# A change to a kernel

A Trainium2 kernel in Tile. Each change is traced through the code before it is run; then its result is given, and at the end why.

## The inputs

From the reference program:

~~~python
D_MODEL = 1024
BATCH = 1
SEQ = 256
DEPTH = 1
HEAD_DIM = 64
N_HEADS = D_MODEL // HEAD_DIM
N_DIFF_HEADS = N_HEADS // 4
DIFF_WIDTH = N_DIFF_HEADS * 2 * HEAD_DIM
N_MOBA_HEADS = N_HEADS // 2
MOBA_WIDTH = N_MOBA_HEADS * HEAD_DIM
MIX_WIDTH = DIFF_WIDTH + MOBA_WIDTH
ROT_DIM = HEAD_DIM // 4
ROPE_THETA = 500000.0
MOBA_BLOCK = 256
MOBA_TOPK = 3
MOBA_Q_CHUNK = 32
DIFF_Q_BLOCK = 128
D_FF = -(-8 * D_MODEL // (3 * 256)) * 256
ALPHA = (2.0 * DEPTH) ** 0.25
BETA = (8.0 * DEPTH) ** -0.25
LN_EPS = 1e-5
kernel_name = "hymba_diffattn_moba_deepnorm"
_drawn_inputs = setup_inputs
def setup_inputs(seed: int = 0) -> dict:
    key = jax.random.key(seed)
    ks = jax.random.split(key, 12)
    L, D = DEPTH, D_MODEL
    x = jax.random.normal(ks[0], (BATCH, SEQ, D), jnp.float32)
    w_in = jax.random.normal(ks[1], (L, D, 3 * MIX_WIDTH), jnp.float32) * D ** -0.5
    col = jnp.arange(3 * MIX_WIDTH)
    is_v = ((col >= 2 * DIFF_WIDTH) & (col < 3 * DIFF_WIDTH)) | (col >= 3 * DIFF_WIDTH + 2 * MOBA_WIDTH)
    w_in = w_in * jnp.where(is_v, BETA, 1.0).astype(jnp.float32)
    diff_lambda = jax.random.normal(ks[2], (L, 4, HEAD_DIM), jnp.float32) * 0.1
    diff_subln_g = 1.0 + 0.02 * jax.random.normal(ks[3], (L, 2 * HEAD_DIM), jnp.float32)
    w_o = jax.random.normal(ks[4], (L, MIX_WIDTH, D), jnp.float32) * MIX_WIDTH ** -0.5 * BETA
    ln1_g = 1.0 + 0.02 * jax.random.normal(ks[5], (L, D), jnp.float32)
    ln1_b = 0.02 * jax.random.normal(ks[6], (L, D), jnp.float32)
    w_ffn_in = jax.random.normal(ks[7], (L, D, 2 * D_FF), jnp.float32) * D ** -0.5 * BETA
    w_ffn_out = jax.random.normal(ks[8], (L, D_FF, D), jnp.float32) * D_FF ** -0.5 * BETA
    ln2_g = 1.0 + 0.02 * jax.random.normal(ks[9], (L, D), jnp.float32)
    ln2_b = 0.02 * jax.random.normal(ks[10], (L, D), jnp.float32)
    return {"x": x, "w_in": w_in, "diff_lambda": diff_lambda, "diff_subln_g": diff_subln_g,
            "w_o": w_o, "ln1_g": ln1_g, "ln1_b": ln1_b, "w_ffn_in": w_ffn_in,
            "w_ffn_out": w_ffn_out, "ln2_g": ln2_g, "ln2_b": ln2_b}
def setup_inputs(seed=0):
    import zlib
    import numpy as np
    out = dict(_drawn_inputs(seed))
    spreads = {}
    factors = {'diff_subln_g': 22.985, 'ln1_g': 2.687, 'ln1_b': 2.731, 'ln2_g': 8.261, 'ln2_b': 8.34}
    for name, (base, spread) in spreads.items():
        noise = np.random.default_rng([zlib.crc32(name.encode()), seed]).standard_normal(out[name].shape)
        drawn = base * np.exp(spread * noise) if base else spread * noise
        out[name] = __import__('jax').numpy.asarray(drawn.astype(out[name].dtype))
    for name, factor in factors.items():
        out[name] = (out[name] * factor).astype(out[name].dtype)
    return out
~~~

## The kernel

This version passes the check below.

~~~python
import math
from contextlib import ExitStack
import numpy as np
import concourse.bass as bass
import concourse.tile as tile
from concourse import mybir
from concourse.masks import make_identity
from concourse._compat import with_exitstack
F32 = mybir.dt.float32
F32R = mybir.dt.float32r
BF16 = mybir.dt.bfloat16
AF = mybir.ActivationFunctionType
ALU = mybir.AluOpType
P = 128
S = 256
D = 1024
KT = D // P
DFF = 2816
NF = DFF // P
NCH = DFF // 256
HD = 64
HALF = 8
NEG = -3.0e38
ALPHA = 2.0 ** 0.25
LAMBDA0 = 0.8 - 0.6 * math.exp(-0.3 * 0)
EPS = 1e-5
WARM = 7
LOAD_PIECES = {1: 4, 2: 4, 3: 4, 4: 4, 5: 4, 6: 2, 7: 2}
SPLIT_PIECES = {16: 4, 17: 4, 18: 4, 19: 4}
FIN0, FIN1, FIN2, FIN3 = (20, 26), (4, 7), 31, 20
SCORES0, SCORES1 = (15, 28), (5, 11)
COMBINE, DIFF_PT = 12, (22, 25, 28, 31)
SEVEN = (2, 3, 4, 6, 7)
SWAP = [(i + HALF) % 16 if i < 16 else i for i in range(32)]
@with_exitstack
def hybrid_layer_kernel(ctx, tc, xT, xr, w_in, w_o, w_f1, w_f2, cols, rows, lamb, rot, tri, out):
    nc = tc.nc
    const = ctx.enter_context(tc.tile_pool(name="const", bufs=1))
    wraw = ctx.enter_context(tc.tile_pool(name="wraw", bufs=4))
    whi = ctx.enter_context(tc.tile_pool(name="whi", bufs=4))
    wlo = ctx.enter_context(tc.tile_pool(name="wlo", bufs=4))
    small = ctx.enter_context(tc.tile_pool(name="small", bufs=2))
    psA = ctx.enter_context(tc.tile_pool(name="psA", bufs=4, space=bass.MemoryType.PSUM))
    psB = ctx.enter_context(tc.tile_pool(name="psB", bufs=4, space=bass.MemoryType.PSUM))
    units = []
    for c in range(6):
        for h in range(2):
            units.append(w_in[c, :, 4 * h : 4 * h + 4, :])
    for u in range(4):
        units.append(w_o[u])
    for c in range(NCH):
        for h in range(2):
            units.append(w_f1[c, :, 4 * h : 4 * h + 4, :])
    for u in range(NCH):
        units.append(w_f2[u])
    NU = len(units)
    raw, hi, lo = {}, {}, {}
    state = {"load": 0, "split": 0}
    def load_unit(u, pieces=1):
        t = wraw.tile([P, 4, 512], F32, tag="raw", name=f"raw{u}")
        if u - (NU - NCH) in SEVEN:
            for a, b, w in ((3, 1, 1), (0, 0, 1), (1, 2, 2)):
                nc.sync.dma_start(t[:, a : a + w, :], units[u][:, b : b + w, :])
            raw[u] = t
            return
        n = 4 // pieces
        for i in range(pieces):
            d = nc.sync.dma_start(t[:, i * n : (i + 1) * n, :], units[u][:, i * n : (i + 1) * n, :])
            if u < 8:
                tc.keep_in_program_order(d)
        raw[u] = t
    def split(u, r, s):
        h, l = hi[u][:, s, :], lo[u][:, s, :]
        if u < 8:
            src = r[:, s, :].rearrange("p i (h t d) -> p i t h d", t=2, d=32)
            h, l = (v.rearrange("p i (t h d) -> p i t h d", t=2, d=32) for v in (h, l))
        else:
            src = r[:, s, :]
        nc.scalar.copy(h, src)
        nc.vector.tensor_sub(l, src, h.bitcast(F32))
    def split_gen(u, pieces):
        h = whi.tile([P, 4, 512], F32R, tag="hi", name=f"hi{u}")
        l = wlo.tile([P, 4, 512], F32R, tag="lo", name=f"lo{u}")
        n = 4 // pieces
        r = raw.pop(u)
        hi[u], lo[u] = h, l
        for i in range(pieces):
            s = slice(i * n, (i + 1) * n)
            split(u, r, s)
            yield
    def split_unit(u, pieces=1):
        for _ in split_gen(u, pieces):
            pass
    def spread(units_, pieces, steps):
        gens = [(u, p) for u in units_ for p in range(pieces)]
        live = {}
        def emit(u):
            if u not in live:
                live[u] = split_gen(u, pieces)
                state["split"] = u + 1
            next(live[u])
        hooks = {}
        for i, (u, p) in enumerate(gens):
            hooks.setdefault(i * steps // len(gens), []).append(lambda u=u: emit(u))
        return hooks
    def ahead(u, loads=4, splits=2):
        while state["load"] <= min(u + loads, NU - 1):
            n = state["load"]
            load_unit(n, LOAD_PIECES.get(n, 1))
            state["load"] += 1
        while state["split"] <= min(u + splits, NU - 1):
            n = state["split"]
            split_unit(n, SPLIT_PIECES.get(n, 2))
            state["split"] += 1
    def mm3(ps, sh, sl, mh, ml, first, last):
        nc.tensor.matmul(ps, sh, mh, start=first, stop=False)
        nc.tensor.matmul(ps, sh, ml, start=False, stop=False)
        nc.tensor.matmul(ps, sl, mh, start=False, stop=last)
    warm = const.tile([P, 512], BF16, name="warm")
    nc.vector.memset(warm, 0.0)
    tbl = const.tile([P, 2], F32, name="tbl")
    nc.vector.memset(tbl, 0.0)
    nc.scalar.activation(tbl[:, 1:2], tbl[:, 0:1], AF.Exp)
    wps = psB.tile([P, 512], F32, tag="b", name="wps")
    for i in range(WARM):
        nc.tensor.matmul(wps, warm[:, :P], warm, start=True, stop=True)
    mp = ctx.enter_context(ExitStack())
    mpool = mp.enter_context(tc.tile_pool(name="mpool", bufs=1))
    mixh = mpool.tile([P, 8, S], F32R, name="mixh")
    mixl = mpool.tile([P, 8, S], F32R, name="mixl")
    x_sb = mpool.tile([P, 2, D], F32, name="x_sb")
    axT = ctx.enter_context(ExitStack())
    xpool = axT.enter_context(tc.tile_pool(name="xpool", bufs=1))
    xTr = wraw.tile([P, KT, S], F32, tag="raw", name="xTr")
    xTh = xpool.tile([P, KT, S], F32R, name="xTh")
    xTl = xpool.tile([P, KT, S], F32R, name="xTl")
    raw[0] = wraw.tile([P, 4, 512], F32, tag="raw", name="raw0")
    hi[0] = whi.tile([P, 4, 512], F32R, tag="hi", name="hi0")
    lo[0] = wlo.tile([P, 4, 512], F32R, tag="lo", name="lo0")
    pin = tc.keep_in_program_order
    raw[1] = wraw.tile([P, 4, 512], F32, tag="raw", name="raw1")
    def load_x(a, b):
        pin(nc.sync.dma_start(xTr[:, a:b, :], xT[:, a:b, :]))
    def load_w(k):
        d = nc.sync.dma_start(raw[k // 4][:, k % 4, :], units[k // 4][:, k % 4, :])
        if k:
            pin(d)
    def split_x(a, b, copy=nc.scalar.copy):
        s = slice(a, b)
        copy(xTh[:, s, :], xTr[:, s, :])
        nc.vector.tensor_sub(xTl[:, s, :], xTr[:, s, :], xTh[:, s, :].bitcast(F32))
    load_w(0)
    load_x(0, 1)
    load_x(1, 2)
    load_w(1)
    load_x(2, 3)
    load_w(2)
    load_x(3, 4)
    load_w(3)
    load_x(4, 6)
    load_w(4)
    load_w(5)
    load_x(6, 8)
    load_w(6)
    load_w(7)
    for i in range(4):
        h, l, src = (v[:, i, :].rearrange(e + " -> p t h d", t=2, d=32) for v, e in
                     ((hi[0], "p (t h d)"), (lo[0], "p (t h d)"), (raw[0], "p (h t d)")))
        nc.scalar.copy(h, src)
        split_x(i, i + 1, nc.vector.tensor_copy if i == 0 else nc.scalar.copy)
        nc.vector.tensor_sub(l, src, h.bitcast(F32))
    split_x(4, 6)
    split_x(6, 8)
    state["load"] = 2
    state["split"] = 1
    cs_sb = const.tile([P, 2, S], F32, name="cs_sb")
    mask = const.tile([P, S], F32, name="mask")
    nc.gpsimd.memset(cs_sb[:, 0, :], 1.0)
    nc.gpsimd.memset(cs_sb[:, 1, :], 0.0)
    nc.gpsimd.memset(mask[:, :P], 0.0)
    cols_sb = const.tile([P, 1], F32, name="cols_sb")
    lam_in = const.tile([P, 4, HD], F32, name="lam_in")
    ahead(0, loads=3, splits=-1)
    for h in range(0, P, 32):
        tc.keep_in_program_order(nc.sync.dma_start(cs_sb[h : h + 2 * HALF, :, :], rot))
    tc.keep_in_program_order(nc.sync.dma_start(mask[:, P:], tri))
    ahead(0, splits=-1)
    tc.keep_in_program_order(nc.sync.dma_start(cols_sb, cols))
    tc.keep_in_program_order(nc.sync.dma_start(lam_in, bass.AP(tensor=lamb.tensor, offset=lamb.offset, ap=[[0, P], [HD, 4], [1, HD]])))
    ident = const.tile([P, P], F32, name="ident")
    make_identity(nc, ident)
    mhalf = const.tile([P, 8], F32, name="mhalf")
    nc.gpsimd.memset(mhalf, -0.5)
    apool = axT.enter_context(tc.tile_pool(name="apool", bufs=1))
    V = [apool.tile([P, 2, 512], F32, name=f"V{i}") for i in range(2)]
    QH, QL, SH, QA = {}, {}, {}, {}
    def qk_tiles(c, part):
        QH[c, part] = apool.tile([P, 2, S], F32R, tag=f"h{c % 2}{part}", name=f"h{c}_{part}")
        QL[c, part] = apool.tile([P, 2, S], F32R, tag=f"l{c % 2}{part}", name=f"l{c}_{part}")
    epool = axT.enter_context(tc.tile_pool(name="epool", bufs=1))
    rpool = axT.enter_context(tc.tile_pool(name="rpool", bufs=3))
    cos2 = cs_sb[:, 0:1, :].to_broadcast([P, 2, S])
    sin2 = cs_sb[:, 1:2, :].to_broadcast([P, 2, S])
    def rope(c, bs, ps):
        m = bs.stop - bs.start
        if bs.start == 0:
            qk_tiles(c, 0)
            SH[c] = rpool.tile([P, 2, S], F32, tag="sh", name=f"sh{c}", bufs=2)
            QA[c] = rpool.tile([P, 2, S], F32, tag="qk", name=f"a{c}", bufs=2)
        sh, a, h, l = SH[c][:, bs, :], QA[c][:, bs, :], QH[c, 0][:, bs, :], QL[c, 0][:, bs, :]
        nc.vector.stream_shuffle(sh, ps, SWAP)
        nc.vector.tensor_mul(a, ps, cos2[:, :m, :])
        nc.vector.tensor_mul(sh, sh, sin2[:, :m, :])
        def finish():
            nc.vector.tensor_add(a, a, sh)
            nc.scalar.copy(h, a)
            nc.vector.tensor_sub(l, a, h.bitcast(F32))
        return finish
    def plain(c, bs, ps):
        if bs.start == 0:
            qk_tiles(c, 1)
        h, l = QH[c, 1][:, bs, :], QL[c, 1][:, bs, :]
        nc.scalar.copy(h, ps)
        nc.vector.tensor_sub(l, ps, h.bitcast(F32))
    E0, E1, negm, ls, rl = {}, {}, {}, {}, {}
    behind = {}
    def run(*fs):
        with tc.issue_after(behind["ins"]) if behind else ExitStack():
            for f in fs:
                f()
    def alloc_group(g):
        E0[g] = epool.tile([P, 8, P], F32, tag=f"E0", name=f"E0{g}", bufs=1)
        E1[g] = epool.tile([P, 8, S], F32, tag=f"E1", name=f"E1{g}", bufs=1)
        negm[g] = small.tile([P, 2, 8], F32, tag="negm", name=f"negm{g}")
        ls[g] = small.tile([P, 2, 8], F32, tag="ls", name=f"ls{g}")
        rl[g] = small.tile([P, 2, 8], F32, tag="rl", name=f"rl{g}")
    def scores(g, b):
        cq, ck = 2 * g, 2 * g + 1
        pr = [psB.tile([P, 3 * P], F32, tag="b", name=f"s{g}_{b}_{s}") for s in range(4)]
        terms = [(A, B, part) for A, B in ((QH, QH), (QL, QH), (QH, QL)) for part in range(2)]
        for q, o, n in ((slice(P, S), 0, S), (slice(0, P), S, P)):
            for m, (A, B, part) in enumerate(terms):
                for s in range(4):
                    r = slice(32 * s, 32 * s + 32)
                    nc.tensor.matmul(pr[s][:, o : o + n], A[cq, part][r, b, q], B[ck, part][r, b, :n],
                                     start=m == 0, stop=m == len(terms) - 1)
        for s in range(4):
            u = 4 * b + s
            for i, (e, p, m) in enumerate(((E0[g][:, u, :], pr[s][:, S:], mask[:, P:]), (E1[g][:, u, :], pr[s][:, :S], mask))):
                behind["ins"] = nc.vector.tensor_tensor_reduce(
                    out=e, in0=p, in1=m, scale=-0.125, scalar=3.4e38, op0=ALU.add, op1=ALU.min,
                    accum_out=negm[g][:, i, u : u + 1]).ins
                nc.scalar.activation(e, e, AF.Exp, bias=negm[g][:, i, u : u + 1], scale=-1.0,
                                     accum_out=ls[g][:, i, u : u + 1])
    def pt_transposes(name, e0, e1):
        ps = psB.tile([P, 3, P], F32, tag="b", name="pp" + name)
        nc.tensor.transpose(ps[:, 0, :], e0, ident)
        nc.tensor.transpose(ps[:, 1, :], e1[:, :P], ident)
        nc.tensor.transpose(ps[:, 2, :], e1[:, P:], ident)
        pt = rpool.tile([P, 3, P], F32, tag="pt", name="pt" + name, bufs=6)
        nc.scalar.copy(pt, ps)
        return pt
    PT = {}
    def diff_combine():
        sc = small.tile([P, 2, 4], F32, tag="sc", name="sc")
        nc.vector.reciprocal(rl[0], ls[0])
        nc.vector.tensor_mul(sc, ls[0][:, :, 0::2], rl[0][:, :, 1::2])
        nc.vector.tensor_scalar(sc, sc, nlam, None, op0=ALU.mult)
        for h in range(4):
            for i, E in enumerate((E0[0], E1[0])):
                nc.vector.scalar_tensor_tensor(E[:, 2 * h, :], E[:, 2 * h + 1, :], sc[:, i, h : h + 1], E[:, 2 * h, :],
                                               op0=ALU.mult, op1=ALU.add)
    def diff_pt(h):
        PT[0, h] = pt_transposes(f"d{h}", E0[0][:, 2 * h, :], E1[0][:, 2 * h, :])
    def diff_pv():
        pv = [psB.tile([P, 4, P], F32, tag="b", name=f"dpv{i}") for i in range(2)]
        for h in range(4):
            vh = slice(h * P, (h + 1) * P)
            nc.tensor.matmul(pv[0][:, h, :], PT[0, h][:, 0, :], V[0][:, 0, vh], start=True, stop=True)
        for h in range(4):
            vh = slice(h * P, (h + 1) * P)
            nc.tensor.matmul(pv[1][:, h, :], PT[0, h][:, 1, :], V[0][:, 0, vh], start=True, stop=False)
            nc.tensor.matmul(pv[1][:, h, :], PT[0, h][:, 2, :], V[0][:, 1, vh], start=False, stop=True)
        od = []
        for i in range(2):
            r0 = rl[0][:, i, 0::2]
            ss = small.tile([P, 4], F32, tag="ss", name=f"ss{i}")
            sq = small.tile([P, P], F32, tag="sq", name=f"sq{i}", bufs=1)
            o = rpool.tile([P, 4, P], F32, tag="qk", name=f"od{i}", bufs=2)
            nc.vector.tensor_mul(o, pv[i], r0[:, :, None].to_broadcast([P, 4, P]))
            for h in range(4):
                nc.scalar.activation(sq, o[:, h, :], AF.Square, accum_out=ss[:, h : h + 1])
            f = small.tile([P, 4], F32, tag="ff", name=f"ff{i}")
            nc.vector.tensor_scalar(ss, ss, 1.0 / P, EPS, op0=ALU.mult, op1=ALU.add)
            nc.gpsimd.tensor_tensor(f, ss, mhalf[:, :4], op=ALU.pow)
            nc.vector.tensor_mul(o, o, f[:, :, None].to_broadcast([P, 4, P]))
            od.append(o)
        return od
    def diff_mix(i, o):
        ps = psB.tile([P, 4, P], F32, tag="b", name=f"dm{i}")
        for h in range(4):
            nc.tensor.transpose(ps[:, h, :], o[:, h, :], ident)
        q = slice(i * P, (i + 1) * P)
        nc.scalar.activation(mixh[:, 0:4, q], ps, AF.Copy, scale=gsub)
        nc.vector.scalar_tensor_tensor(mixl[:, 0:4, q], ps, gsub, mixh[:, 0:4, q].bitcast(F32),
                                       op0=ALU.mult, op1=ALU.subtract)
    def moba_norm(u):
        nc.vector.tensor_scalar(E0[1][:, u, :], E0[1][:, u, :], rl[1][:, 0, u : u + 1], None, op0=ALU.mult)
        nc.scalar.activation(E1[1][:, u, :], E1[1][:, u, :], AF.Copy, scale=rl[1][:, 1, u : u + 1])
    def moba_pt(u):
        PT[1, u] = pt_transposes(f"m{u}", E0[1][:, u, :], E1[1][:, u, :])
    def moba_pv(j):
        ps = psB.tile([P, S], F32, tag="b", name=f"mpv{j}")
        for s in range(2):
            u = 2 * j + s
            r = slice(64 * s, 64 * s + 64)
            vh = slice(u * HD, (u + 1) * HD)
            pt = PT[1, u].rearrange("p a b -> p (a b)")
            nc.tensor.matmul(ps[r, :], V[1][:, 0, vh], pt[:, :S], start=True, stop=False)
            nc.tensor.matmul(ps[r, P:], V[1][:, 1, vh], pt[:, S:], start=False, stop=True)
        nc.scalar.copy(mixh[:, 4 + j, :], ps)
        nc.vector.tensor_sub(mixl[:, 4 + j, :], ps, mixh[:, 4 + j, :].bitcast(F32))
    def lambda_prep():
        pr = const.tile([P, 2, HD], F32, name="lpr")
        sm = const.tile([P, 2], F32, name="lsm")
        nl = const.tile([P, 1], F32, name="nlam")
        nc.vector.tensor_mul(pr, lam_in[:, 0::2, :], lam_in[:, 1::2, :])
        nc.vector.tensor_reduce(sm, pr, axis=mybir.AxisListType.X, op=ALU.add)
        nc.scalar.activation(sm, sm, AF.Exp)
        nc.vector.tensor_sub(nl, sm[:, 1:2], sm[:, 0:1])
        nc.vector.tensor_scalar(nl, nl, -LAMBDA0, None, op0=ALU.add)
        gs = const.tile([P, 1], F32, name="gsub")
        nc.vector.tensor_scalar(gs, cols_sb[:, 0:1], 1.0 - LAMBDA0, None, op0=ALU.mult)
        return nl, gs
    def proj_tok(ps, c, t, k):
        u, i = 2 * c + k // 4, k % 4
        ts_ = slice(t * P, (t + 1) * P)
        mm3(ps, xTh[:, k, ts_], xTl[:, k, ts_], hi[u][:, i, :], lo[u][:, i, :], k == 0, k == KT - 1)
    def proj_qkT(c, side):
        pool, tag = (psB, "b") if c == 1 else (psA, "acc")
        pss = [pool.tile([P, 2, S], F32, tag=tag, name=f"pj{c}_{b}") for b in range(4 if c < 2 else 2)]
        kb = {0: 1, 1: 4}.get(c, KT)
        order = [(j, k0 + k) for k0 in range(0, KT, kb) for j in range(4) for k in range(kb)]
        fin = []
        ahead(2 * c, splits=-1)
        bg = spread([1] + [2] if c == 0 else [3, 4, 5] if c == 1 else [2 * c + 2, 2 * c + 3], 4, 28)
        for n, (j, k) in enumerate(order):
            if n == 16:
                ahead(2 * c + 1, splits=-1)
            for f in side.get(n, []) + bg.get(n, []):
                run(f)
            u, i = 2 * c + k // 4, k % 4
            ws = slice(j * P, (j + 1) * P)
            ps = pss[j][:, 0, :] if c < 2 else pss[j // 2][:, j % 2, :]
            mm3(ps, hi[u][:, i, ws], lo[u][:, i, ws], xTh[:, k, :], xTl[:, k, :], k == 0, k == KT - 1)
            if k == KT - 1 and c < 2:
                done = [j] if c else list(range(4)) if j == 3 else []
                for jj in done:
                    bs, p1 = slice(jj % 2, jj % 2 + 1), pss[jj][:, 0:1, :]
                    if jj < 2:
                        fin.append(rope(c, bs, p1))
                    else:
                        plain(c, bs, p1)
            elif k == KT - 1 and j == 1:
                run(lambda: side.setdefault((FIN2, FIN3)[c - 2], []).append(rope(c, slice(0, 2), pss[0])))
            elif k == KT - 1 and j == 3:
                run(lambda: plain(c, slice(0, 2), pss[1]))
        return fin
    def proj_v(c, side):
        pss = [psA.tile([P, 512], F32, tag="acc", name=f"pj{c}_{t}") for t in range(2)]
        ahead(2 * c, splits=-1)
        bg = spread([2 * c + 2, 2 * c + 3], 4, 14)
        for n, (t, k) in enumerate((t, k) for t in range(2) for k in range(KT)):
            if n == 8:
                ahead(2 * c + 1, splits=-1)
            for f in side.get(n, []) + bg.get(n, []):
                run(f)
            proj_tok(pss[t], c, t, k)
            if k == KT - 1:
                nc.scalar.copy(V[c - 4][:, t, :], pss[t])
    fin = proj_qkT(0, {})
    nlam, gsub = lambda_prep()
    fin = proj_qkT(1, {FIN0[i]: [f] for i, f in enumerate(fin)})
    tc.keep_in_program_order(nc.sync.dma_start(x_sb, xr.rearrange("(t p) d -> p t d", p=P)))
    alloc_group(0)
    sc = {FIN1[i]: [f] for i, f in enumerate(fin)}
    for b in range(2):
        sc.setdefault(SCORES0[b], []).append(lambda b=b: scores(0, b))
    proj_qkT(2, sc)
    sc = {COMBINE: [diff_combine]}
    for h in range(4):
        sc.setdefault(DIFF_PT[h], []).append(lambda h=h: diff_pt(h))
    proj_qkT(3, sc)
    alloc_group(1)
    proj_v(4, {SCORES1[b]: [lambda b=b: scores(1, b)] for b in range(2)})
    od = {}
    def run_diff_pv():
        od["o"] = diff_pv()
    def norm1():
        nc.vector.reciprocal(rl[1], ls[1])
    sd = {4: [run_diff_pv], 5: [norm1] + [lambda u=u: moba_norm(u) for u in range(8)],
          12: [lambda: diff_mix(0, od["o"][0])], 14: [lambda: diff_mix(1, od["o"][1])]}
    for n, u in enumerate(range(6)):
        sd.setdefault(8 + n, []).append(lambda u=u: moba_pt(u))
    proj_v(5, sd)
    acc = [[psA.tile([P, 512], F32, tag="acc", name=f"wo{t}_{n}") for n in range(2)] for t in range(2)]
    def wo(t, n, half):
        u = 12 + 2 * half + n
        ts_ = slice(t * P, (t + 1) * P)
        for i in range(4):
            e = 4 * half + i
            mm3(acc[t][n], mixh[:, e, ts_], mixl[:, e, ts_], hi[u][:, i, :], lo[u][:, i, :], e == 0, e == 7)
    ahead(12, splits=3)
    wo(0, 0, 0)
    moba_pv(0)
    moba_pt(6)
    moba_pt(7)
    moba_pv(1)
    wo(0, 1, 0)
    moba_pv(2)
    moba_pv(3)
    axT.close()
    lnp = ctx.enter_context(tc.tile_pool(name="lnp", bufs=1, side="right"))
    xp = ExitStack()
    x1T = xp.enter_context(tc.tile_pool(name="xp", bufs=1, side="right")).tile([P, KT, 2, S], F32R, name="x1T")
    x1T_h, x1T_l = x1T[:, :, 0, :], x1T[:, :, 1, :]
    x1 = lnp.tile([P, 2, D], F32, name="x1")
    z = mpool.tile([P, 2, D], F32, name="z")
    def load_rows(i):
        t = lnp.tile([P, 2, D], F32, tag="rows", name=f"rows{i}")
        nc.gpsimd.dma_start(t, bass.AP(tensor=rows.tensor, offset=rows.offset + 2 * i * D, ap=[[0, P], [D, 2], [1, D]]))
        return t
    rows1 = load_rows(0)
    st = {}
    def ln_part(name, t, n, res, ps):
        if n == 0:
            st[name, t] = small.tile([P, 4, 6], F32, tag="st", name=f"st{name}{t}")
        s = slice(n * 512, (n + 1) * 512)
        nc.vector.scalar_tensor_tensor(z[:, t, s], res[:, t, s], ALPHA, ps, op0=ALU.mult, op1=ALU.add)
        nc.vector.bn_stats(st[name, t][:, n, :], z[:, t, s])
    def ln_stats(name, t):
        mv = small.tile([P, 2], F32, tag="mv", name=f"mv{name}{t}")
        rs = small.tile([P, 1], F32, tag="rs", name=f"rs{name}{t}")
        n = 4 if (name, t) == ("f", 1) else 2
        nc.vector.bn_aggr(mv, st[name, t][:, :n, :].rearrange("p a b -> p (a b)"))
        nc.vector.tensor_scalar(rs, mv[:, 1:2], EPS, None, op0=ALU.add)
        nc.gpsimd.tensor_tensor(rs, rs, mhalf[:, :1], op=ALU.pow)
        return mv, rs
    def ln1_apply(t, mv, rs):
        for n in range(2):
            s = slice(n * 512, (n + 1) * 512)
            nc.vector.scalar_tensor_tensor(x1[:, t, s], z[:, t, s], mv[:, 0:1], rows1[:, 0, s],
                                           op0=ALU.subtract, op1=ALU.mult)
            nc.vector.scalar_tensor_tensor(x1[:, t, s], x1[:, t, s], rs, rows1[:, 1, s],
                                           op0=ALU.mult, op1=ALU.add)
    def ln1_T(t, half):
        pt = psB.tile([P, 4, P], F32, tag="b", name=f"xt{t}_{half}")
        ts_ = slice(t * P, (t + 1) * P)
        ks = slice(4 * half, 4 * half + 4)
        for i in range(4):
            k = 4 * half + i
            nc.tensor.transpose(pt[:, i, :], x1[:, t, k * P : (k + 1) * P], ident)
        nc.scalar.copy(x1T_h[:, ks, ts_], pt)
        nc.vector.tensor_sub(x1T_l[:, ks, ts_], pt, x1T_h[:, ks, ts_].bitcast(F32))
    wo(1, 0, 0)
    ahead(12)
    wo(0, 0, 1)
    ln_part("a", 0, 0, x_sb, acc[0][0])
    wo(0, 1, 1)
    ln_part("a", 0, 1, x_sb, acc[0][1])
    mvr = ln_stats("a", 0)
    ln1_apply(0, *mvr)
    wo(1, 1, 0)
    ahead(13)
    wo(1, 0, 1)
    ln_part("a", 1, 0, x_sb, acc[1][0])
    ln1_T(0, 0)
    ln1_T(0, 1)
    ahead(14)
    wo(1, 1, 1)
    ln_part("a", 1, 1, x_sb, acc[1][1])
    mvr = ln_stats("a", 1)
    ln1_apply(1, *mvr)
    ahead(15)
    mp.close()
    hp = ctx.enter_context(tc.tile_pool(name="hp", bufs=1))
    hTh, hTl = {}, {}
    for c in range(NCH):
        shape = [P, 7, P] if c in SEVEN else [P, 2, S]
        hTh[c] = hp.tile(shape, F32R, name=f"hTh{c}")
        hTl[c] = hp.tile(shape, F32R, name=f"hTl{c}")
    f1x = ExitStack()
    hq = f1x.enter_context(tc.tile_pool(name="hq", bufs=2))
    rpool2 = f1x.enter_context(tc.tile_pool(name="rpool2", bufs=2))
    rows2 = load_rows(1)
    def glu_store(c, sl, h):
        nc.scalar.copy(hTh[c][sl], h)
        nc.vector.tensor_sub(hTl[c][sl], h, hTh[c][sl].bitcast(F32))
    def ffn_rows(c, t, mid=()):
        ps = psB.tile([P, 512], F32, tag="b", name=f"fr{c}_{t}")
        ts_ = slice(t * P, (t + 1) * P)
        for k in range(KT):
            if k == 4:
                for f in mid:
                    f()
            u, i = 16 + 2 * c + k // 4, k % 4
            mm3(ps, x1T_h[:, k, ts_], x1T_l[:, k, ts_], hi[u][:, i, :], lo[u][:, i, :], k == 0, k == KT - 1)
        sg = rpool2.tile([P, 256], F32, tag="v0", name=f"sgr{c}_{t}")
        nc.scalar.activation(sg, ps[:, :256], AF.Silu)
        h = rpool2.tile([P, 256], F32, tag="v1", name=f"hr{c}_{t}")
        nc.vector.tensor_mul(h, sg, ps[:, 256:])
        return h
    def ffn_rows_T(c, t, h):
        pt = psB.tile([P, 2, P], F32, tag="b", name=f"ht{c}_{t}")
        for i in range(2):
            nc.tensor.transpose(pt[:, i, :], h[:, i * P : (i + 1) * P], ident)
        glu_store(c, (slice(None), slice(0, 2), slice(t * P, (t + 1) * P)), pt)
    def ffn_cols(c, j):
        parts = []
        for g, pool, tag in ((0, psA, "acc"), (1, psB, "b")):
            ps = pool.tile([P, 2, S], F32, tag=tag, name=f"fc{c}_{j}_{g}")
            for k in range(KT):
                u, i = 16 + 2 * c + k // 4, k % 4
                ws = slice(g * 256 + j * P, g * 256 + (j + 1) * P)
                nc.tensor.matmul(ps, hi[u][:, i, ws], x1T[:, k], start=k == 0, stop=False)
                nc.tensor.matmul(ps[:, 0, :], lo[u][:, i, ws], x1T[:, k, 0, :], start=False, stop=k == KT - 1)
            v = rpool2.tile([P, 256], F32, tag=f"v{g}", name=f"v{c}_{j}_{g}")
            nc.scalar.copy(v, ps[:, 1, :])
            nc.vector.tensor_add(v, v, ps[:, 0, :])
            parts.append(v)
        gate, up = parts
        nc.scalar.activation(gate, gate, AF.Silu)
        if c not in SEVEN:
            nc.vector.tensor_mul(up, up, gate)
            glu_store(c, (slice(None), j, slice(None)), up)
            return
        if j == 0:
            HQ[c] = hq.tile([P, 8, P], F32, tag="hq", name=f"hq{c}")
        q = HQ[c]
        tiles = lambda v: v.rearrange("p (t n) -> p t n", t=2)
        nc.vector.tensor_mul(q[:, 0:8:7, :] if j == 0 else q[:, 1:3, :], tiles(up), tiles(gate))
        if j == 0:
            nc.vector.tensor_sub(q[:, 6, :], q[:, 0, :], q[:, 7, :])
            return
        nc.vector.tensor_sub(q[:, 4, :], q[:, 7, :], q[:, 2, :])
        nc.vector.tensor_sub(q[:, 5, :], q[:, 4, :], q[:, 0, :])
        nc.vector.tensor_add(q[:, 3, :], q[:, 1, :], q[:, 5, :])
        glu_store(c, slice(None), q[:, 0:7, :])
    HQ = {}
    h00 = ffn_rows(0, 0)
    ahead(17)
    h10 = ffn_rows(1, 0, (lambda: ln1_T(1, 0), lambda: ln1_T(1, 1)))
    ffn_rows_T(0, 0, h00)
    h01 = ffn_rows(0, 1)
    ffn_rows_T(1, 0, h10)
    h11 = ffn_rows(1, 1)
    ahead(19)
    ffn_rows_T(0, 1, h01)
    for c in range(2, NCH):
        ahead(16 + 2 * c)
        ffn_cols(c, 0)
        if c == 2:
            ffn_rows_T(1, 1, h11)
        ahead(17 + 2 * c)
        ffn_cols(c, 1)
    f1x.close()
    xp.close()
    U0 = 16 + 2 * NCH
    TAIL = NCH - 3
    tq = ctx.enter_context(tc.tile_pool(name="tq", bufs=2))
    TH, TL = {}, {}
    bank = {}
    for n_ in ("1", "6", "5", "7"):
        bank[n_] = psA.tile([P, 512], F32, tag="acc", name=f"fo{n_}")
    for n_ in ("c11", "c12", "c21", "c22"):
        bank[n_] = psB.tile([P, 512], F32, tag="b", name=f"fo{n_}")
    opened = set()
    def prods(v):
        u = U0 + v
        H, L = hTh[v], hTl[v]
        W = lambda i: (hi[u][:, i, :], lo[u][:, i, :])
        if v not in SEVEN:
            A = lambda t, kk: (H[:, kk, t * P : (t + 1) * P], L[:, kk, t * P : (t + 1) * P])
            return {f"c{t + 1}{n + 1}": [(A(t, kk), W(2 * kk + n)) for kk in range(2)]
                    for t in range(2) for n in range(2)}
        A = lambda i: (H[:, i, :], L[:, i, :])
        T = lambda i: (TH[v][:, i, :], TL[v][:, i, :])
        return {"1": [(A(0), W(0))], "c11": [(A(1), W(1))], "6": [(A(5), T(1))], "5": [(A(4), W(3))],
                "c12": [(A(3), W(2))], "7": [(A(6), T(0))], "c21": [(A(2), T(2))]}
    def fo(name, v, last, ps=None, cs=slice(0, 512)):
        todo = prods(v).get(name, ())
        for m, ((ah, al), (wh, wl)) in enumerate(todo):
            key = name if ps is None else ps.name
            for i, (x, w) in enumerate(((ah, wh), (ah, wl), (al, wh))):
                nc.tensor.matmul(bank[name] if ps is None else ps, x, w[:, cs], start=key not in opened,
                                 stop=last and (m, i) == (len(todo) - 1, 2))
                opened.add(key)
    def split_seven(v):
        u = U0 + v
        r = raw.pop(u)
        t = wraw.tile([P, 4, 512], F32, tag="raw", name=f"t{u}")
        nc.vector.tensor_add(t[:, 0:2, :], r[:, 0:3:2, :], r[:, 3:4, :].to_broadcast([P, 2, 512]))
        hi[u] = whi.tile([P, 4, 512], F32R, tag="hi", name=f"hi{u}")
        lo[u] = wlo.tile([P, 4, 512], F32R, tag="lo", name=f"lo{u}")
        TH[v] = tq.tile([P, 3, 512], F32R, tag="th", name=f"th{u}")
        TL[v] = tq.tile([P, 3, 512], F32R, tag="tl", name=f"tl{u}")
        nc.scalar.copy(hi[u][:, 0:3, :], r[:, 0:3, :])
        nc.vector.tensor_add(t[:, 2, :], t[:, 0, :], r[:, 2, :])
        nc.vector.tensor_add(t[:, 3, :], t[:, 2, :], r[:, 1, :])
        nc.vector.tensor_sub(lo[u][:, 0:3, :], r[:, 0:3, :], hi[u][:, 0:3, :].bitcast(F32))
        nc.scalar.copy(hi[u][:, 3, :], t[:, 0, :])
        nc.scalar.copy(TH[v], t[:, 1:4, :])
        nc.vector.tensor_sub(lo[u][:, 3, :], t[:, 0, :], hi[u][:, 3, :].bitcast(F32))
        nc.vector.tensor_sub(TL[v], t[:, 1:4, :], TH[v].bitcast(F32))
    def ahead2(v, splits):
        u = U0 + v
        while state["load"] <= min(u + 3, NU - 1):
            load_unit(state["load"])
            state["load"] += 1
        while state["split"] <= min(u + splits, NU - 1):
            n = state["split"]
            state["split"] += 1
            if n - U0 in SEVEN:
                split_seven(n - U0)
            else:
                split_unit(n, 1)
    zt = lambda t, n: z[:, t, 512 * n : 512 * n + 512]
    xt = lambda t, n: x1[:, t, 512 * n : 512 * n + 512]
    def combine():
        uw = wraw.tile([P, 3, 512], F32, tag="raw", name="uw")
        nc.scalar.copy(uw[:, 2, :], bank["1"])
        nc.vector.scalar_tensor_tensor(zt(0, 0), xt(0, 0), ALPHA, bank["1"], op0=ALU.mult, op1=ALU.add)
        nc.vector.tensor_add(uw[:, 0, :], uw[:, 2, :], bank["6"])
        for t in range(2):
            nc.vector.scalar_tensor_tensor(zt(t, 1), xt(t, 1), ALPHA, bank["5"], op0=ALU.mult, op1=ALU.add)
        nc.vector.tensor_add(uw[:, 1, :], uw[:, 0, :], bank["7"])
        nc.vector.tensor_sub(z[:, :, 512:], z[:, :, 512:], uw[:, 0:2, :])
        nc.vector.scalar_tensor_tensor(zt(1, 0), xt(1, 0), ALPHA, uw[:, 1, :], op0=ALU.mult, op1=ALU.add)
    for v in range(TAIL):
        ahead2(v, 2)
        for name in ("1", "c11", "5", "c12", "6", "7", "c21", "c22"):
            fo(name, v, name in ("1", "5", "6", "7", "c22") and not any(w in SEVEN or name == "c22" for w in range(v + 1, TAIL) if (w in SEVEN) != (name == "c22")))
    z = wraw.tile([P, 2, D], F32, tag="raw", name="z2")
    for v in range(TAIL, NCH):
        ahead2(v, 2)
    combine()
    tail = range(TAIL, NCH)
    st["f", 0] = small.tile([P, 4, 6], F32, tag="st", name="stf0")
    st["f", 1] = small.tile([P, 4, 6], F32, tag="st", name="stf1")
    nc.vector.tensor_add(zt(1, 1), zt(1, 1), bank["c22"])
    for t in range(2):
        for n in range(2):
            name = f"c{t + 1}{n + 1}"
            if (t, n) != (1, 1):
                for v in tail:
                    fo(name, v, v == NCH - 1)
                nc.vector.tensor_add(zt(t, n), zt(t, n), bank[name])
                if t == 0:
                    nc.vector.bn_stats(st["f", 0][:, n, :], zt(0, n))
                else:
                    for j in range(2):
                        nc.vector.bn_stats(st["f", 1][:, j, :], z[:, 1, 256 * j : 256 * j + 256])
                continue
            for j in range(2):
                cs, zs = slice(256 * j, 256 * j + 256), slice(512 + 256 * j, 768 + 256 * j)
                ps = psB.tile([P, 256], F32, tag="b", name=f"fo_tail{j}")
                for v in tail:
                    fo(name, v, v == NCH - 1, ps, cs)
                nc.vector.tensor_add(z[:, t, zs], z[:, t, zs], ps)
                nc.vector.bn_stats(st["f", t][:, 2 + j, :], z[:, t, zs])
        mv, rs = ln_stats("f", t)
        def center(a, b):
            nc.vector.scalar_tensor_tensor(z[:, t, a:b], z[:, t, a:b], mv[:, 0:1], rows2[:, 0, a:b],
                                           op0=ALU.subtract, op1=ALU.mult)
        def finish(a, b):
            nc.vector.scalar_tensor_tensor(z[:, t, a:b], z[:, t, a:b], rs, rows2[:, 1, a:b], op0=ALU.mult, op1=ALU.add)
            nc.sync.dma_start(out[t * P : (t + 1) * P, a:b], z[:, t, a:b])
        if t == 0:
            for n in range(2):
                center(512 * n, 512 * n + 512)
                finish(512 * n, 512 * n + 512)
        else:
            center(0, 512)
            finish(0, 512)
            center(512, 1024)
            finish(512, 768)
            finish(768, 1024)
def _constants():
    inv = np.float32(500000.0) ** (-np.arange(0, 16, 2, dtype=np.float32) / np.float32(16))
    ang = np.arange(S, dtype=np.float32)[:, None] * inv.astype(np.float32)[None, :]
    cos, sin = np.cos(ang).astype(np.float32), np.sin(ang).astype(np.float32)
    rot = np.stack([np.concatenate([cos, cos], 1).T, np.concatenate([-sin, sin], 1).T], axis=1)
    tri = np.where(np.arange(P)[None, :] <= np.arange(P)[:, None], 0.0, NEG)
    return np.ascontiguousarray(rot), np.ascontiguousarray(tri.astype(np.float32))
def _layout(x, w_in, diff_lambda, diff_subln_g, w_o, ln1_g, ln1_b, w_ffn_in, w_ffn_out, ln2_g, ln2_b):
    a = lambda v: np.ascontiguousarray(np.asarray(v))
    x2 = a(x)[0]
    wi = a(w_in)[0].reshape(KT, P, 6, 512)
    wi = wi[:, :, [0, 1, 3, 4, 2, 5], :].transpose(2, 1, 0, 3)
    wo = a(w_o)[0].reshape(2, 4, P, 2, 512).transpose(0, 3, 2, 1, 4).reshape(4, P, 4, 512)
    f1 = a(w_ffn_in)[0].reshape(KT, P, 2, NCH, 256).transpose(3, 1, 0, 2, 4).reshape(NCH, P, KT, 512)
    f2 = a(w_ffn_out)[0].reshape(NCH, 2, P, 2, 512).transpose(0, 2, 1, 3, 4).reshape(NCH, P, 4, 512)
    rows = np.stack([a(ln1_g)[0], a(ln1_b)[0], a(ln2_g)[0], a(ln2_b)[0]])
    rot, tri = _constants()
    return {
        "xT": a(x2.T.reshape(KT, P, S).transpose(1, 0, 2)),
        "xr": a(x2),
        "w_in": a(wi),
        "w_o": a(wo),
        "w_f1": a(f1),
        "w_f2": a(f2),
        "cols": a(diff_subln_g)[0][:, None],
        "rows": a(rows),
        "lamb": a(diff_lambda)[0],
        "rot": rot,
        "tri": tri,
    }
def kernel(**inputs):
    import concourse.bacc as _bacc
    from concourse.bass_utils import run_bass_kernel_spmd as _run
    nc = _bacc.Bacc("TRN2", target_bir_lowering=False, num_devices=1)
    arrays, args = {}, []
    for name, v in _layout(**inputs).items():
        arrays[f"in_{name}_dram"] = v
        args.append(nc.dram_tensor(f"in_{name}_dram", v.shape, mybir.dt.from_np(v.dtype), kind="ExternalInput").ap())
    args.append(nc.dram_tensor("out_0_dram", (S, D), F32, kind="ExternalOutput").ap())
    with tile.TileContext(nc) as tc:
        hybrid_layer_kernel(tc, *args)
    r = _run(nc, [arrays], core_ids=[0])
    return r.results[0]["out_0_dram"].reshape(1, S, D)
~~~

## The check

Each version is built for the chip and then run in the instruction-level simulator with its race detector on. The run must end, and the outputs must be finite and agree with the reference within bounds. A version can fail by a data race, a semaphore race, a deadlock, NaN or inf, wrong values, a read of memory that it has not written, or a refusal by the build. The simulator fills memory that was never written with NaN and refuses most reads of bytes that still belong to an earlier tile. Tile gives a tile its slot at its first write; tiles of one tag take their slots in the order in which the code first writes them, while other ready work may be reordered; a deadlock over slots is found when the kernel is built.

## Change 1, to the kernel above

~~~diff
--- before.py
+++ after.py
@@ -29,7 +29,7 @@
 SPLIT_PIECES = {16: 4, 17: 4, 18: 4, 19: 4}
 FIN0, FIN1, FIN2, FIN3 = (20, 26), (4, 7), 31, 20
 SCORES0, SCORES1 = (15, 28), (5, 11)
-COMBINE, DIFF_PT = 12, (22, 25, 28, 31)
+COMBINE, DIFF_PT = 8, (14, 15, 16, 17)
 SEVEN = (2, 3, 4, 6, 7)
 SWAP = [(i + HALF) % 16 if i < 16 else i for i in range(32)]
 @with_exitstack
@@ -387,18 +387,20 @@
     for b in range(2):
         sc.setdefault(SCORES0[b], []).append(lambda b=b: scores(0, b))
     proj_qkT(2, sc)
-    sc = {COMBINE: [diff_combine]}
+    proj_qkT(3, {})
+    alloc_group(1)
+    sc = {SCORES1[b]: [lambda b=b: scores(1, b)] for b in range(2)}
+    sc.setdefault(COMBINE, []).append(diff_combine)
     for h in range(4):
         sc.setdefault(DIFF_PT[h], []).append(lambda h=h: diff_pt(h))
-    proj_qkT(3, sc)
-    alloc_group(1)
-    proj_v(4, {SCORES1[b]: [lambda b=b: scores(1, b)] for b in range(2)})
+    proj_v(4, sc)
     od = {}
     def run_diff_pv():
         od["o"] = diff_pv()
     def norm1():
         nc.vector.reciprocal(rl[1], ls[1])
-    sd = {4: [run_diff_pv], 5: [norm1] + [lambda u=u: moba_norm(u) for u in range(8)],
+    sd = {n - 16: fs for n, fs in sc.items() if n > 15}
+    sd |= {4: [run_diff_pv], 5: [norm1] + [lambda u=u: moba_norm(u) for u in range(8)],
           12: [lambda: diff_mix(0, od["o"][0])], 14: [lambda: diff_mix(1, od["o"][1])]}
     for n, u in enumerate(range(6)):
         sd.setdefault(8 + n, []).append(lambda u=u: moba_pt(u))
~~~

### Trace

1. The diff, in order.
 - Constants: `COMBINE` goes 12 to 8, and `DIFF_PT` goes (22, 25, 28, 31) to (14, 15, 16, 17).
 - `proj_qkT(3, sc)` becomes `proj_qkT(3, {})`, and `alloc_group(1)` now precedes `diff_combine` and all `diff_pt`. Tags touched: `E0`, `E1` (bufs=1), `negm`, `ls`, `rl`, `sc`.
 - `proj_v(4, sc)` now carries scores at 5 and 11, the combine at 8 and the transposes from 14. Tags touched: psB `b` (4 slots) and `pt` (6 slots).
 - `sd` takes keys above 15, shifted by 16, then `|=` adds the old entries.

2. Are all hooks still run? `proj_v` counts n = 0..15. Keys 5, 8, 11, 14, 15 run in c=4. Keys 16 and 17 become 0 and 1 of c=5. The `|=` keys are 4, 5, 12, 14, so nothing is overwritten, and the later `setdefault(8 + n, ...)` adds to 8..13. `run_diff_pv` at 4 follows h=3 at 1, so `PT[0, 0..3]` all exist by then. No KeyError and no unwritten `PT`.

3. Does `proj_qkT(3, {})` still finish its rope? At j=1, k=7 (n=15) it does `side.setdefault((FIN2, FIN3)[c - 2], [])`, key 20 of the fresh dict. n=20 comes later, so the hook runs and `QH[3, 0]`, `QL[3, 0]` are written before `scores(1, 0)`. This closes.

4. Program order of accesses to the E tiles:
 - `scores(0, 0)`, `scores(0, 1)` write `E0[0]`, `E1[0]` during c=2.
 - c=4, n=5: `scores(1, 0)` first writes `E0[1]`, `E1[1]` through `out=e` of `tensor_tensor_reduce`.
 - c=4, n=8: `diff_combine` reads and writes `E0[0]`, `E1[0]`.
 - c=4, n=14, 15 and c=5, n=0, 1: `diff_pt` transposes `E0[0][:, 2 * h, :]` and `E1[0][:, 2 * h, :]`.

 Both groups are declared `tag=f"E0" ... bufs=1` and `tag=f"E1" ... bufs=1`: one slot each. A tile's release depends on all its accessors, so `E0[1]` cannot take its slot until the last `diff_pt(3)` transpose has read `E0[0]`. In code order that read lies after the write that waits for it.

5. Could the scheduler hoist the group 0 work ahead of n=5, since other ready work may be reordered? For `diff_combine` the hook is called through `run`, which enters `tc.issue_after(behind["ins"])`. At n=5 `scores(1, 0)` sets `behind["ins"]` on each of its eight reductions; the last is s=3, i=1, writing `E1[1][:, 3, :]`. At n=8 every vector instruction of `diff_combine` (`reciprocal`, `tensor_mul`, `tensor_scalar`, eight `scalar_tensor_tensor`) therefore gets an edge behind that reduction. That reduction needs the `E1` slot, whose release needs those same `scalar_tensor_tensor` instructions. The edges form a cycle, and hoisting is forbidden.

6. Does a way out remain if that edge is set aside? Follow psB, tag `b`, four slots. `scores(1, 0)` allocates `pr` = 4 tiles, and each takes a slot at its first matmul. Each `pr[s]` is read by `tensor_tensor_reduce` into `E0[1]` and `E1[1]`, so none is released before those tiles have slots. `diff_pt(0)` needs `ppd0`, also tag `b`; its first write follows the four tiles of `scores(1, 0)` and the four of `scores(1, 1)` in code order. One tag's tiles are first written in that order, so `ppd0` waits for four releases from `scores(1, 0)` and more, these wait for `E0[1]`, and `E0[1]` waits for the transpose into `ppd0`. This is a second cycle, independent of step 5.

7. Do `negm`, `ls`, `rl` add a fault? They have bufs=2, so groups 0 and 1 each hold a slot: `ls[0]` and `rl[0]` survive `alloc_group(1)`. No stale read arises there.

8. Could the moved order instead show as group 1 overwriting group 0, giving wrong values? The slot passes only after release, so the write is held back rather than let through. The effect is a wait, not corruption.

9. Remaining places: `pt` has 6 slots; d0..d3 and m0, m1 fill them, and m2 at n=10 follows `diff_pv` at 4, which ends the d tiles. `moba_norm` at 5 uses `E0[1]` after both scores calls. These close.

10. Weighing: steps 5 and 6 each give a cycle on every schedule, through the single `E0`/`E1` slots, with the `issue_after` edge in one and the four `b` banks in the other. No other fault was met. The forecast is a slot deadlock, to be reported while the kernel is built, at the first write of `E0[1]` or `E1[1]` in `scores(1, 0)`.

Verdict before the run: it deadlocks (chance of passing: 3 in 100).

### Result

The version deadlocked.

~~~text
DeadlockException: Deadlock detected!
Tile raw14_1158 (needed by I-1159, InstDMACopy from kernel.py::68) is waiting for a slot of tag 'raw' of pool 'wraw' (bufs=4); all of that tag's slots are held by raw10_781, raw11_852, raw12_922, raw13_1031.
Tile E01_915 (needed by I-999, InstCustomDveAnt from kernel.py::250) is waiting for a slot of tag 'E0' of pool 'epool' (bufs=1); all of that tag's slots are held by E00_496.
Tile s1_1_0_1058 (needed by I-1062, InstMatmult from kernel.py::245) is waiting for a slot of tag 'b' of pool 'psB' (bufs=4); all of that tag's slots are held by s1_0_0_947, s1_0_1_948, s1_0_2_949, s1_0_3_950.
If the tiles on a line above must be live at the same time, raise bufs= for their tag or give some of them another tag.
  line 729, in kernel: with tile.TileContext(nc) as tc:
~~~

## Trying a fix

Steps 4 to 6 found it: E01_915 waits at I-999 for the one E0 slot, held by E00_496, and s1_1_0_1058 waits behind s1_0_0_947 to s1_0_3_950. The repair must put every group 0 read before `scores(1, 0)` at 5, still in `proj_v(4)`.

~~~diff
--- before.py
+++ after.py
@@ -30,5 +30,5 @@
 FIN0, FIN1, FIN2, FIN3 = (20, 26), (4, 7), 31, 20
 SCORES0, SCORES1 = (15, 28), (5, 11)
-COMBINE, DIFF_PT = 8, (14, 15, 16, 17)
+COMBINE, DIFF_PT = 0, (1, 2, 3, 4)
 SEVEN = (2, 3, 4, 6, 7)
 SWAP = [(i + HALF) % 16 if i < 16 else i for i in range(32)]
~~~

The combine at 0 and transposes at 1 to 4 of `proj_v(4)` end group 0's use of E0 and E1 before `scores(1, 0)` at 5, and `ppd0` to `ppd3` precede its score banks. The combine's edge then points to `scores(0, 1)`. No space is added, `sd` merely starts empty, and `pt` still has six slots. The early `alloc_group(1)` takes no slot before its first write, so little risk remains. Chance of passing: 95 in 100.

The patched version passed the check.

The run confirms that the wait over slots is gone; the patched version was not run on a chip. The patch cures the fault for the check and keeps the work in `proj_v(4)`. It gives up placing the combine and transposes between and after the `scores(1, b)` calls, and `n > 15` now selects nothing. The "must" in the text before the patch is too strong: second `E0` and `E1` slots, if they fit, would also break the wait.

## Why change 1 failed

The facts stated with the check say that a tile takes its slot at its first write; the message shows that this write waits while an earlier tile holds the slot, and an earlier tile gives it up only after all its uses. In the passing kernel `diff_combine` and the four `diff_pt` calls ran in `proj_qkT(3, sc)`, so group 0's use of `E0` and `E1` ended in code order before `scores(1, 0)`. Change 1 puts those calls at 8 and 14 to 17, after `scores(1, 0)` at 5, whose first write of `E0[1]` waits for the slot that they must free, while they wait in turn behind `scores(1, 0)`. The `raw` line is likely a consequence: the last piece of unit 10 is split behind the blocked reduction.

On a chip. The build stops while the instructions are being ordered, so no program exists and nothing reaches a chip.

The trace in hindsight. The forecast of a slot deadlock was right. Steps 4 to 6 decided it, and they hold. The message confirms the `E0` wait and the full `b` tag; it does not print the `issue_after` edge, so that chain rests on the code. The trace did not foresee the `raw` line. In the patched version both cycles are gone, since the combine and the transposes come before `scores(1, 0)`.

To carry over. When a change puts the last uses of a tile after the first write of a later tile that needs its slot, check that none of those uses is tied to the waiting write by data, by `issue_after` or by slots of another tag. A later place in code order is not a fault by itself, since ready work may be reordered; keeping the last uses ahead of the write is the simple way to avoid such ties.
